# A change to a kernel

A Trainium2 kernel in Tile. Each change is traced through the code before it is run; then its result is given, and at the end why.

## The inputs

From the reference program:

~~~python
D_MODEL = 1024
BATCH = 1
SEQ = 1024
DEPTH = 1
MLA_HEADS = 8
MLA_Q_LORA = 256
MLA_KV_LORA = 128
MLA_NOPE_DIM = 64
MLA_ROPE_DIM = 32
MLA_V_DIM = 64
ROPE_THETA = 10000.0
Q_BLOCK = 128
SC_DIM = 256
SC_WIDTH = 3
SSD_HEADS = 4
SSD_HEAD_DIM = 64
SSD_GROUPS = 2
SSD_STATE = 128
SSD_CONV_WIDTH = 4
SSD_CHUNK = 128
FFN_DIM = 2816
FFN_CONV_WIDTH = 3
NORM_EPS = 1e-6
MLA_QK_DIM = MLA_NOPE_DIM + MLA_ROPE_DIM
MLA_OUT = MLA_HEADS * MLA_V_DIM
SSD_DIM = SSD_HEADS * SSD_HEAD_DIM
SSD_CONV_DIM = SSD_DIM + 2 * SSD_GROUPS * SSD_STATE
SSD_IN = SSD_DIM + SSD_CONV_DIM + SSD_HEADS
IN_WIDTHS = (MLA_Q_LORA, MLA_KV_LORA, MLA_ROPE_DIM, SC_DIM, SC_DIM, SC_DIM, SSD_IN)
IN_SPLITS = tuple(int(v) for v in np.cumsum(IN_WIDTHS)[:-1])
D_IN = sum(IN_WIDTHS)
D_MIX = MLA_OUT + SC_DIM + SSD_DIM
kernel_name = "hybrid_mla_shortconv_ssd_convffn"
~~~

The reference program's inputs, by name, type and shape:

~~~text
x: float32 [1, 1024, 1024]
positions: int32 [1, 1024]
norm_mix_pre: float32 [1, 1024]
norm_mix_post: float32 [1, 1024]
norm_ffn_pre: float32 [1, 1024]
norm_ffn_post: float32 [1, 1024]
w_in: float32 [1, 1024, 2212]
mla_q_norm: float32 [1, 256]
mla_w_q_up: float32 [1, 256, 768]
mla_kv_norm: float32 [1, 128]
mla_w_kv_up: float32 [1, 128, 1024]
sc_conv_w: float32 [1, 3, 256]
ssd_conv_w: float32 [1, 4, 768]
ssd_conv_b: float32 [1, 768]
ssd_dt_bias: float32 [1, 4]
ssd_a_log: float32 [1, 4]
ssd_d: float32 [1, 4]
ssd_norm: float32 [1, 256]
w_out: float32 [1, 1024, 1024]
ffn_w_up: float32 [1, 1024, 5632]
ffn_conv_w: float32 [1, 3, 5632]
ffn_conv_b: float32 [1, 5632]
ffn_w_down: float32 [1, 2816, 1024]
~~~

## The kernel

This version passes the check below. Parts that the changes do not touch are left out, as marked.

~~~python
import math
from contextlib import ExitStack
import concourse.bass as bass
import concourse.tile as tile
from concourse import mybir
from concourse._compat import with_exitstack
F32 = mybir.dt.float32
F32R = mybir.dt.float32r
BF16 = mybir.dt.bfloat16
I32 = mybir.dt.int32
AF = mybir.ActivationFunctionType
ALU = mybir.AluOpType
PSUM = bass.MemoryType.PSUM
DRAM = bass.MemoryType.DRAM
D = 1024
T = 1024
H = 8
# ... lines 18 to 21 left out
FFN = 2816
# ... lines 23 to 26 left out
NT = T // 128
NJ = FFN // 128
# ... lines 29 to 37 left out
def trunk(ctx: ExitStack, tc: tile.TileContext, x, xt, pos, cp, cst, amask, gains, wqkv, win, wqn, wqr, wkn,
          wv, wout, wup, wdn, out):
    nc = tc.nc
    pe, act, dve, pool, sp = nc.tensor, nc.scalar, nc.vector, nc.gpsimd, nc.sync
    def newpool(stack, name, bufs=1, **kw):
        if kw.get("space") is not DRAM:
            kw.setdefault("reuse_waits", "tile")
        return stack.enter_context(tc.tile_pool(name=name, bufs=bufs, **kw))
    const = newpool(ctx, "const")
    small = newpool(ctx, "small")
    wst = newpool(ctx, "wst")
# ... lines 49 to 61 left out
    def load_raw(src, w=1024):
        if more and more[2] % 3 == 2:
            raw = more[0].tile([128, 1024], F32, name="xraw")
        else:
            raw = wst.tile([128, 1024], F32, name="raw", bufs=2)
        if more:
            more[2] += 1
        sp.dma_start(out=raw[:, 0:w], in_=src)
        return raw
    more = []
    def split_w(raw, w=1024, eng=None):
        if more and more[1] % 4 == 3:
            hi = more[0].tile([128, 1024], F32R, name="xhi")
            lo = more[0].tile([128, 1024], F32R, name="xlo")
        else:
            hi = wst.tile([128, 1024], F32R, name="whi", bufs=3)
            lo = wst.tile([128, 1024], F32R, name="wlo", bufs=3)
# ... lines 79 to 81 left out
        (eng or pool).tensor_tensor(out=lo[:, 0:w], in0=raw[:, 0:w], in1=hi[:, 0:w].bitcast(F32), op=ALU.subtract)
        return hi, lo
    def load_w(src, w=1024):
        return split_w(load_raw(src, w), w)
    def mm3(ps, ah, al, bh, bl, start, stop):
        pe.matmul(ps, ah, bh, start=start, stop=False)
        pe.matmul(ps, ah, bl, start=False, stop=False)
        return pe.matmul(ps, al, bh, start=False, stop=stop)
    def rsqrt(sp_, v, n, tag, bufs=2):
# ... lines 91 to 102 left out
    def rsqrt_act(sp_, v, n, tag, bufs=2):
        y = sp_.tile([128, n], F32, name=tag + "_y", bufs=bufs)
        t = sp_.tile([128, n], F32, name=tag + "_t", bufs=bufs)
        act.activation(t, v, AF.Sqrt)
        dve.reciprocal(out=y, in_=t)
        dve.tensor_tensor(out=t, in0=y, in1=y, op=ALU.mult)
        dve.scalar_tensor_tensor(out=t, in0=t, scalar=-0.5, in1=v, op0=ALU.mult, op1=ALU.mult)
        dve.scalar_tensor_tensor(out=y, in0=t, scalar=1.5, in1=y, op0=ALU.add, op1=ALU.mult)
        return y
# ... lines 112 to 123 left out
    def bank(tag="sk"):
# ... lines 125 to 138 left out
    def mean_square(t):
        xk = st1.tile([128, D], F32, name="xk", bufs=4)
        junk = st1.tile([128, D], BF16, name="junk", bufs=1)
        sp.dma_start(out=xk, in_=x[t * 128:(t + 1) * 128, :])
        act.activation(junk, xk, AF.Square, accum_out=x_ss[:, t:t + 1])
# ... lines 144 to 163 left out
        act.activation(hs, ang, AF.Sin, scale=0.5)
# ... lines 165 to 167 left out
    with ExitStack() as g0:
        st = newpool(g0, "st0")
# ... lines 170 to 173 left out
        for _ in range(10):
# ... lines 175 to 218 left out
        sp.dma_start(out=dr, in_=sb)
        sp.dma_start(out=dst, in_=dr.rearrange("a b -> (a b)").partition_broadcast(dst.shape[0]))
    col_to_rows(rx, NT, small, rB, "rx")
    with ExitStack() as g2:
        st = newpool(g2, "st2")
# ... lines 224 to 229 left out
        sp.dma_start(out=rope_d, in_=tb)
        jk = st.tile([128, 256], BF16, name="jk")
# ... lines 232 to 235 left out
        v2 = st.tile([128, 2, NT], F32, name="v2")
# ... lines 237 to 251 left out
        for i in range(3):
            g = par("qn", i) if i < 2 else par("kvn")
            for hf in range(2):
# ... lines 255 to 260 left out
                dh, dl = qkvT[i][:, 0, ts], qkvT[i][:, 1, ts]
# ... lines 262 to 269 left out
        lo, hi = slice(0, 16), slice(16, 32)
        for a_, b_, op in ((lo, hi, ALU.subtract), (hi, lo, ALU.add)):
# ... lines 272 to 282 left out
        sp.dma_start(out=krope_d, in_=ks.bitcast(F32))
# ... lines 284 to 288 left out
    xp = newpool(a, "xp")
    xbc = [xp.tile([128, 2, T], F32, name=f"xbc{i}") for i in range(3)]
    marks = []
    def in_tile(src, after=None):
# ... lines 293 to 312 left out
    s_ = al.tile([128, 32], F32, name="s_")
    s2 = al.tile([128, 32], F32, name="s2")
# ... lines 315 to 342 left out
    sp.dma_start(out=acs_d.rearrange("c h l -> (c h) l"), in_=acr)
    for i in range(6):
        u = in_tile(win[i], last_sq if i == 2 else None)
        if i == 1:
            tc.add_manual_dep(first_tr.ins, marks[2].ins.name,
                              mybir.DependencyInfo(mybir.DependencyClass.NoSync, mybir.DependencyReason.DATA),
                              reason="the norms of c_q and c_kv take that long")
        acc = ut.tile([128, T], F32, name="acc", bufs=1)
        act.activation(acc, u, AF.Identity, scale=par("sdw", i * 4 + 3), bias=par("sdb", i))
# ... lines 352 to 356 left out
    with ExitStack() as g4:
        st = newpool(g4, "st4")
# ... lines 359 to 366 left out
        for hf in range(2):
            ts = slice(hf * 512, (hf + 1) * 512)
            pp = [bank(), bank()]
            for j in range(2):
                cs = slice(j * 128, (j + 1) * 128)
                for k in range(2):
                    mm3(pp[j], whv[:, k, cs], wlv[:, k, cs], qT[k][:, 0, ts], qT[k][:, 1, ts], k == 0, k == 1)
            for j in range(2):
                t1 = st.tile([128, 512], F32, name="t1", bufs=2)
                t2 = st.tile([128, 512], F32, name="t2", bufs=1)
# ... lines 377 to 381 left out
                dve.tensor_tensor(out=qr[:, 1, :], in0=t1, in1=qr[:, 0, :].bitcast(F32), op=ALU.subtract)
                sp.dma_start(out=qrope_d[j, :, :, ts], in_=qr.bitcast(F32))
    ss = ExitStack()
# ... lines 385 to 389 left out
    for c in range(NT):
        cs = slice(c * 128, (c + 1) * 128)
        aB = sd.tile([128, 4, 128], F32, name="aB", bufs=2)
        sp.dma_start(out=aB, in_=acs_d[c].rearrange("h l -> (h l)").partition_broadcast(128))
# ... lines 394 to 396 left out
        for h in range(4):
            dve.scalar_tensor_tensor(out=dg[:, h, :], in0=aB[:, h, :], scalar=acs[:, c * 4 + h:c * 4 + h + 1],
                                     in1=maskT, op0=ALU.subtract, op1=ALU.add)
        act.activation(dg, dg, AF.Exp)
        px = bank()
        for i in range(2):
            pe.transpose(px[:, i * 128:(i + 1) * 128], xs[:, i, cs], ident)
        for i in range(2):
            pe.transpose(px[:, 256 + i * 128:256 + (i + 1) * 128], Bm[:, i, cs], ident)
# ... lines 406 to 408 left out
        if c < NT - 1:
            bt = sd.tile([128, 256], F32, name="bt")
            act.copy(bt, px[:, 256:512])
            xe = sd.tile([128, 4, 64], F32, name="xe")
            dve.tensor_tensor(out=xe, in0=xd, in1=dg[:, :, 127:128].broadcast_to([128, 4, 64]), op=ALU.mult)
        psc = bank()
        for g in range(2):
            pe.matmul(psc[:, g * 128:(g + 1) * 128], Bm[:, g, cs], Cm[:, g, cs], start=True, stop=True)
        M = dg
        dve.tensor_tensor(out=M.rearrange("p (g r) l -> p g r l", g=2),
                          in0=psc[:, 0:256].rearrange("p (g l) -> p g l", g=2).unsqueeze(2).broadcast_to(
                              [128, 2, 2, 128]),
                          in1=dg.rearrange("p (g r) l -> p g r l", g=2), op=ALU.mult)
        if c > 0:
            Cd = sd.tile([128, 4, 128], F32, name="Cd")
            dve.tensor_tensor(out=Cd.rearrange("p (g r) l -> p g r l", g=2),
                              in0=Cm[:, :, cs].unsqueeze(2).broadcast_to([128, 2, 2, 128]),
                              in1=eB.rearrange("p (g r) l -> p g r l", g=2), op=ALU.mult)
        py = bank()
# ... lines 428 to 432 left out
        if c < NT - 1:
            pst = bank()
# ... lines 435 to 441 left out
            else:
                dve.tensor_tensor(out=new, in0=prev, in1=eB[:, :, 127:128].broadcast_to([128, 4, 64]), op=ALU.mult)
                dve.tensor_tensor(out=new, in0=new, in1=pv, op=ALU.add)
            prev = new
        for i in range(2):
            dve.scalar_tensor_tensor(out=yz[:, i, cs], in0=xs[:, i, cs], scalar=par("dsk", i),
                                     in1=py[:, i * 128:(i + 1) * 128], op0=ALU.mult, op1=ALU.add)
            dve.tensor_tensor(out=yz[:, i, cs], in0=yz[:, i, cs], in1=y[6 + i][:, cs], op=ALU.mult)
        sq = sd.tile([128, 2, 128], F32, name="sq")
        act.activation(sq, yz[:, :, cs], AF.Square)
        for i in range(2):
            pe.matmul(py[:, 256:258], sq[:, i, :], ones, start=i == 0, stop=i == 1)
        dve.tensor_scalar(out=vs[:, c:c + 1], in0=py[:, 256:257], scalar1=1.0 / 256, scalar2=EPS, op0=ALU.mult,
                          op1=ALU.add)
# ... lines 456 to 460 left out
    ss.close()
    for i in range(2):
# ... lines 463 to 465 left out
        acc = ut.tile([128, T], F32, name="acc", bufs=1)
        act.activation(acc, uc, AF.Copy, scale=par("scw", i * 3 + 2))
        taps(acc, uc, "scw", i, 3)
        ub = in_tile(win[10 + 3 * i])
        dve.tensor_tensor(out=y[4 + i], in0=acc, in1=ub, op=ALU.mult)
    a.close()
# ... lines 472 to 474 left out
    b = ExitStack()
    psb = newpool(b, "psb", bufs=2, space=PSUM)
    def sbank(tag):
        return psb.tile([128, 512], F32, name=tag, bufs={"po": 1, "pt": 3, "S": 4}[tag])
# ... lines 479 to 486 left out
    sp.dma_start(out=mstrip, in_=amask)
    for i in range(2):
        sp.dma_start(out=Kt[i][rope0[i]:rope0[i] + ROPE].bitcast(F32), in_=krope_d)
# ... lines 490 to 495 left out
    raw = load_raw(wv, 512)
    act.copy(wvb[0], raw[:, 0:512])
    pool.tensor_tensor(out=wvb[1], in0=raw[:, 0:512], in1=wvb[0].bitcast(F32), op=ALU.subtract)
    def values(q, V, g):
        t = 2 * g
        pv = sbank("pt")
        for u in range(2):
            ts = slice((t + u) * 128, (t + u + 1) * 128)
            ds = slice(q * 256, (q + 1) * 256)
# ... lines 505 to 507 left out
        act.copy(V[:, t:t + 2, :, 0:64], pvv)
        dve.tensor_tensor(out=V[:, t:t + 2, :, 64:128], in0=pvv, in1=V[:, t:t + 2, :, 0:64].bitcast(F32),
                          op=ALU.subtract)
# ... lines 511 to 516 left out
    def first_rows(K, hf, src):
        ts = slice(hf * 512, (hf + 1) * 512)
        act.copy(K[0:64, 0, ts], src[0:64, :])
        return dve.tensor_tensor(out=K[0:64, 1, ts], in0=src[0:64, :], in1=K[0:64, 0, ts].bitcast(F32),
                                 op=ALU.subtract)
    def project(pr):
        cs = slice(pr * 128, (pr + 1) * 128)
# ... lines 524 to 526 left out
        for hf in range(2):
            ts = slice(hf * 512, (hf + 1) * 512)
            pk = sbank("S")
            mm3(pk, wkh[:, cs], wkl[:, cs], kvT[:, 0, ts], kvT[:, 1, ts], True, True)
            if pr:
                act.copy(kst[:, ts], pk)
            else:
                first_rows(Kt[0], hf, pk)
                rest.append((kst, ts, pk))
        for hf in range(2):
            ts = slice(hf * 512, (hf + 1) * 512)
            pq_ = sbank("S")
            for k in range(2):
                mm3(pq_, wqh[:, k, cs], wql[:, k, cs], qT[k][:, 0, ts], qT[k][:, 1, ts], k == 0, k == 1)
            if pr:
                act.copy(qst[:, ts], pq_)
            else:
                last = first_rows(Qt[0], hf, pq_)
                rest.append((qst, ts, pq_))
        for dst, ts, ps in rest:
            (dve.tensor_copy if dst is qst else act.copy)(dst[64:128, ts], ps[64:128, :])
        stage[pr] = kst, qst
        return None if pr else last
    def prepare(h):
        pr, eo = divmod(h, 2)
        if eo == 0:
            last = project(pr)
        K, Q = Kt[eo], Qt[eo]
        rows = slice(eo * 64, eo * 64 + 64)
        for dst, src in ((K, stage[pr][0]), (Q, stage[pr][1])) if h else ():
            pool.tensor_copy(dst[rows, 0, :], src[rows, :])
            last = pool.tensor_tensor(out=dst[rows, 1, :], in0=src[rows, :], in1=dst[rows, 0, :].bitcast(F32),
                                      op=ALU.subtract)
        for j in range(2):
            r0 = rope0[eo] + 16 * j
            sp.dma_start(out=Q[r0:r0 + 16].bitcast(F32), in_=qrope_d[j, 16 * h:16 * (h + 1)])
        return last
    def a8(own):
        return own.tile([128, 4, 512], F32R, name="a8", bufs=3 if own is keep else 11)
    ysp = {}
    def split_y(tp, kh, own):
        ts = slice(tp * 256, (tp + 1) * 256)
        w_ = ysp[tp, kh] = a8(own)
        for k in range(4):
            act.copy(w_[:, k, 0:256], y[4 * kh + k][:, ts])
            dve.tensor_tensor(out=w_[:, k, 256:512], in0=y[4 * kh + k][:, ts], in1=w_[:, k, 0:256].bitcast(F32),
                              op=ALU.subtract)
    def scores(h, g):
# ... lines 575 to 578 left out
        for jj in range(2):
            j = 2 * g + jj
            n = (j + 1) * 128
            qs = slice(j * 128, (j + 1) * 128)
            p = wk_.tile([128, T], F32, name="P", bufs=7)
            first = n if n <= 512 else min(512, n - 256)
            for c, (c0, e_) in enumerate(((0, first), (first, n - first))[:1 + wide]):
                S = sbank("S")
                w = max(256, e_)
                last_score[0] = mm3(S[:, 0:w], Q[:, 0, qs], Q[:, 1, qs], K[:, 0, c0:c0 + w], K[:, 1, c0:c0 + w], True, True)
                dve.tensor_tensor_reduce(out=p[:, c0:c0 + e_], in0=S[:, 0:e_],
                                         in1=mstrip[:, T - n + c0:T - n + c0 + e_], scale=1.0, scalar=-3e38,
                                         op0=ALU.add, op1=ALU.max, accum_out=m[:, 2 * c + jj:2 * c + jj + 1])
            P.append(p)
# ... lines 593 to 596 left out
        for jj in range(2):
            j = 2 * g + jj
            n = (j + 1) * 128
            last_exp[0] = act.activation(P[jj][:, 0:n], P[jj][:, 0:n], AF.Exp, scale=SCALE, bias=m[:, jj:jj + 1],
                                         accum_out=lsum[:, h, j:j + 1])
        return P
    def transposed(P, g, kk):
        pt = sbank("pt")
        if kk == g:
# ... lines 606 to 610 left out
            sl = slice(128, 512)
            parts = ((2 * g, 256), (2 * g + 1, 0))
        else:
# ... lines 614 to 620 left out
            sl = slice(0, 512)
            parts = ((2 * kk, 0), (2 * kk + 1, 256))
        act.copy(pth[:, sl], pt[:, sl])
        dve.tensor_tensor(out=ptl[:, sl], in0=pt[:, sl], in1=pth[:, sl].bitcast(F32), op=ALU.subtract)
        return pth, ptl, parts
    def weighted(h, g, kk, V, pth, ptl, parts):
        last = orders[h == H - 1].index(g) % 2
        if not last and kk == 0:
            po[0] = sbank("po")
        o = po[0][:, (g % 2) * 256:(g % 2 + 1) * 256]
        for z, (kb, c0) in enumerate(parts):
            pe.matmul(o, V[:, kb, h % 4, :], pth[:, c0:c0 + 256], start=kk == 0 and z == 0, stop=False)
            pe.matmul(o, V[:, kb, h % 4, :], ptl[:, c0:c0 + 256], start=False, stop=kk == g and z == 1)
        if last and kk == g:
# ... lines 635 to 637 left out
            act.copy(tmp, po[0][64:128, :])
            dve.tensor_tensor(out=y[pr][eo * 64:eo * 64 + 64, G * 512:(G + 1) * 512], in0=po[0][0:64, :], in1=tmp,
                              op=ALU.add)
            if eo and G == (h < H - 1):
                normalise(pr)
    def normalise(pr):
        if pr == 3:
            raw = [load_raw(wout[k]) for k in (4, 5)]
            with tc.issue_after(prepared.ins):
                for k in (4, 5):
                    wk[k] = split_w(raw[k - 4])
# ... lines 649 to 657 left out
        rows_out[0] = sp.dma_start(out=ld.rearrange("a (j q) -> (a j) q", q=128), in_=lr)
        lB = wk_.tile([128, T], F32, name="lB")
        for eo in range(2):
            spread[0] = sp.dma_start(out=lB[eo * 64:(eo + 1) * 64, :], in_=ld[eo].partition_broadcast(64))
# ... lines 662 to 667 left out
    def drain(n):
        while len(queue) > n:
            weighted(*queue.pop(0))
    prepared = prepare(0)
    orders = (0, 1, 2, 3), (3, 2, 1, 0)
    steps = [(h, g) for h in range(H) for g in orders[h == H - 1]]
    ahead = [scores(*steps[i]) for i in range(1)]
    for i, (h, g) in enumerate(steps):
        if i % 4 == 0:
            if h % 4 == 0:
# ... lines 678 to 681 left out
                with tc.issue_after(last_score[0].ins):
# ... lines 683 to 686 left out
        if i + 1 < len(steps):
            ahead.append(scores(*steps[i + 1]))
        P = ahead.pop(0)
        for kk in range(g + 1):
            queue.append((h, g, kk, V, *transposed(P, g, kk)))
            drain(2)
    drain(0)
    b.close()
    ac = newpool(acts, "ac", bufs=11)
    more.extend((newpool(acts, "wx"), 2, 0))
    cpool = ExitStack()
    psc = newpool(cpool, "psc", space=PSUM)
    def cbank():
        return psc.tile([128, 512], F32, name="cb", bufs=6)
    x2_d = dram.tile([T, D], F32, name="x2_d")
    cw = ExitStack()
    split_y(1, 1, ac)
    split_y(3, 1, ac)
    with tc.issue_after(rows_out[0].ins), tc.issue_after(last_exp[0].ins):
        wk[6] = load_w(wout[6])
    with tc.issue_after(spread[0].ins):
# ... lines 708 to 710 left out
    ypool_s.close()
    rs_ = ExitStack()
# ... lines 713 to 715 left out
    gpost = cgp.tile([128, D], F32, name="gpost")
    sp.dma_start(out=gpost, in_=gains[0].partition_broadcast(128))
    cwk = newpool(cw, "cwk")
    gpre = cwk.tile([128, D], F32, name="gpre")
    sp.dma_start(out=gpre, in_=gains[1].partition_broadcast(128))
    ops = {"11": [a8(ac), a8(ac)], "21": [a8(ac), a8(ac)]}
    hrow = [None] * NT
    H0, H1 = slice(0, 512), slice(512, 1024)
    def put(nm, src, t):
        if nm not in ops:
            own = {"T2": (keep, keep), "22": (keep, ac)}.get(nm, (ac, ac))
            ops[nm] = [a8(o_) for o_ in own]
        ts = slice((t % 4) * 128, (t % 4 + 1) * 128)
        pt = psc.tile([128, 512], F32, name="tp", bufs=2)
        for q in range(4):
            pe.transpose(pt[:, q * 128:(q + 1) * 128], src[:, q * 128:(q + 1) * 128], ident)
        hA, hB = ops[nm]
        ptv = pt.rearrange("p (k t) -> p k t", k=4)
        act.copy(hA[:, :, ts], ptv)
        dve.tensor_tensor(out=hB[:, :, ts], in0=ptv, in1=hA[:, :, ts].bitcast(F32), op=ALU.subtract)
    def sum_put(nm, t, eng, late=False):
        h0, h1 = hrow[t - 4], hrow[t]
        if nm == "22":
            put(nm, h1[:, H1], t)
            return
        if nm == "T1":
            dst, a_, b_ = h1[:, H0], h1[:, H0], h0[:, H0]
        elif nm == "T2":
            dst, a_, b_ = h1[:, H0], h1[:, H1], h1[:, H0]
        elif nm == "T3":
            dst, a_, b_ = h0[:, H0], h1[:, H0], h0[:, H0]
        else:
            dst = cwk.tile([128, 512], F32, name="t4", bufs=2) if t < 6 else h0[:, H1]
            a_, b_ = h0[:, H1], h1[:, H0]
        eng.tensor_tensor(out=dst, in0=a_, in1=b_, op=ALU.subtract)
        if late:
            return dst
        put(nm, dst, t)
    korder = ((4, 5, 6, 7, 0, 1, 2, 3), (1, 2, 3, 0, 7, 6, 5, 4), (6, 5, 4, 7, 0, 1, 2, 3))
    def out_weights(g):
        r = {k: wk[k] for k in korder[g][:3 if g else 4]}
        for k in korder[g][len(r):]:
            r[k] = split_w(load_raw(wout[k]), eng=dve if k % 2 or not g else pool)
# ... lines 759 to 761 left out
    def out_products(g, grp, ws):
        po = [[cbank(), cbank()] for _ in grp]
        for ki, k in enumerate(korder[g]):
            wh, wl = ws[k]
            for i, t in enumerate(grp):
                w_ = ysp[t // 2, k // 4][:, k % 4, :]
                c0 = (t % 2) * 128
                for dh in range(2):
                    ds = slice(dh * 512, (dh + 1) * 512)
                    mm3(po[i][dh], w_[:, c0:c0 + 128], w_[:, 256 + c0:384 + c0], wh[:, ds], wl[:, ds], ki == 0, ki == 7)
        return po
    def load_x(grp):
        r = []
        for t in grp:
            for dh in range(2):
                xk = cxk.tile([128, 512], F32, name="xk", bufs=5)
                act.dma_start(out=xk, in_=x[t * 128:(t + 1) * 128, dh * 512:(dh + 1) * 512])
                r.append(xk)
        return r
    def norms(grp, po, xks):
        jk = cwk.tile([128, 512], BF16, name="jk2")
        n = len(grp)
        def mean(ss):
            v = cwk.tile([128, 3], F32, name="v1", bufs=2)
            dve.tensor_tensor(out=v[:, 0:n], in0=ss[:, 0:n, 0], in1=ss[:, 0:n, 1], op=ALU.add)
            dve.tensor_scalar(out=v[:, 0:n], in0=v[:, 0:n], scalar1=1.0 / D, scalar2=EPS, op0=ALU.mult, op1=ALU.add)
            return rsqrt_act(cwk, v[:, 0:n], n, f"rn{n}")
        ss1 = cwk.tile([128, 3, 2], F32, name="ss1", bufs=2)
        ss2 = cwk.tile([128, 3, 2], F32, name="ss2", bufs=2)
        for i, t in enumerate(grp):
            if t in (0, 4, 6, 7):
                m = cwk.tile([128, D], F32, name="mxa", bufs=2)
            elif t in (1, 5):
                m = cmr.tile([128, D], F32, name="mxb", bufs=2)
            else:
                m = cwk.tile([128, D], F32, name="mxc", bufs=2)
            hrow[t] = m
            for dh in range(2):
                ds = slice(dh * 512, (dh + 1) * 512)
                act.activation(jk, po[i][dh], AF.Square, accum_out=ss1[:, i, dh:dh + 1])
                dve.tensor_tensor(out=m[:, ds], in0=po[i][dh], in1=gpost[:, ds], op=ALU.mult)
        r1 = mean(ss1)
        for i, t in enumerate(grp):
            m = hrow[t]
            for dh in range(2):
                ds = slice(dh * 512, (dh + 1) * 512)
                dve.scalar_tensor_tensor(out=m[:, ds], in0=m[:, ds], scalar=r1[:, i:i + 1], in1=xks[2 * i + dh],
                                         op0=ALU.mult, op1=ALU.add)
                act.activation(jk, m[:, ds], AF.Square, accum_out=ss2[:, i, dh:dh + 1])
            act.dma_start(out=x2_d[t * 128:(t + 1) * 128, :], in_=m)
        r2 = mean(ss2)
        for c_ in (H0, H1):
            for i, t in enumerate(grp):
                m = hrow[t][:, c_]
                dve.scalar_tensor_tensor(out=m, in0=m, scalar=r2[:, i:i + 1], in1=gpre[:, c_], op0=ALU.mult,
                                         op1=ALU.mult)
                if t < 4:
                    put("11" if c_ is H0 else "21", m, t)
    grps = ((0, 1, 4), (5, 2, 3), (6, 7))
    with tc.issue_after(spread[0].ins), tc.issue_after(last_exp[0].ins):
        ws = out_weights(0)
    po = out_products(0, grps[0], ws)
    xks = load_x(grps[0])
    ws = out_weights(1)
    norms(grps[0], po, xks)
# ... lines 827 to 829 left out
    xks = load_x(grps[1])
# ... lines 831 to 834 left out
    norms(grps[1], po, xks)
# ... lines 836 to 841 left out
    xks = load_x(grps[2])
    g_d = dram.tile([NJ, 128, T], F32, name="g_d")
    NE = 3
    fr = ExitStack()
    def half(w, c):
        return [v_[:, c].rearrange("p (k c) -> p k c", k=4) for v_ in w]
    def first_weights(j, rg):
        ta = split_w(rg)
        return {"11": half(ta, H0), "12": half(ta, H1)}
    wts = [first_weights(j, load_raw(wup[j])) for j in range(NE)]
    norms(grps[2], po, xks)
    rs_.close()
    fa = newpool(fr, "fa", side="right")
    fb = newpool(fr, "fb", side="right")
    fu = newpool(fr, "fu", side="right")
    def sab_weights(w, rg, ru, eng):
        sab = fa.tile([128, 1024], F32, name="sab")
        eng.tensor_tensor(out=sab[:, H0], in0=ru[:, H0], in1=ru[:, H1], op=ALU.add)
        eng.tensor_tensor(out=sab[:, H1], in0=sab[:, H0], in1=rg[:, H0], op=ALU.subtract)
        tb = split_w(sab, eng=dve if w is wts[2] else pool)
        w.update({"S1": half(tb, H0), "S2": half(tb, H1)})
        return sab
    def scd_weights(w, rg, ru, sab=None):
        scd = fb.tile([128, 1024], F32, name="scd")
        if sab is None:
            dve.tensor_tensor(out=scd[:, H0], in0=ru[:, H0], in1=ru[:, H1], op=ALU.add)
            dve.tensor_tensor(out=scd[:, H1], in0=scd[:, H0], in1=rg[:, H0], op=ALU.subtract)
            sab = scd
        dve.tensor_tensor(out=scd[:, H0], in0=rg[:, H0], in1=ru[:, H0], op=ALU.subtract)
        dve.tensor_tensor(out=scd[:, H1], in0=rg[:, H1], in1=sab[:, H1], op=ALU.subtract)
        tc_ = split_w(scd, eng=dve if w is wts[2] else pool)
        dh_ = ft.tile([128, 512], F32R, name="a22h", bufs=2)
        dl_ = ft.tile([128, 512], F32R, name="a22l", bufs=2)
        act.copy(dh_, ru[:, H1])
        pool.tensor_tensor(out=dl_, in0=ru[:, H1], in1=dh_.bitcast(F32), op=ALU.subtract)
        w.update({"S3": half(tc_, H0), "S4": half(tc_, H1), "22": half((dh_, dl_), H0)})
    def product(ps, a_, b_, w, start, c=slice(0, 512)):
        wh, wl = w[a_]
        hA, hB = ops[b_]
        for k in range(4):
            for i, (l_, r_) in enumerate(((wh, hA), (wh, hB), (wl, hA))):
                pe.matmul(ps[:, c], l_[:, k, :], r_[:, k, c], start=start and k == 0 and i == 0,
                          stop=k == 3 and i == 2, skip_group_check=not start or c.stop - c.start < 512)
    def conv(dst, i, u):
        act.activation(dst, u, AF.Identity, scale=par("fcw", i * 3 + 2), bias=par("fcb", i))
        taps(dst, u, "fcw", i, 3)
    def pair_first(j, w, early):
        ug = fu.tile([128, T], F32, name="ug", bufs=3)
        b_ = cbank()
        product(b_, "11", "11", w, True)
        act.copy(ug[:, H0], b_)
        if not early:
            return ug, b_
        a_ = cbank()
        product(a_, "12", "21", w, True)
        dve.tensor_tensor(out=ug[:, H0], in0=a_, in1=ug[:, H0], op=ALU.add)
        return ug, b_
    def pair_s1(j, w, ug, b_, early):
        if j < NJ - 1:
            uu = ft.tile([128, T], F32, name="uu", bufs=3)
        else:
            uu = fu.tile([128, T], F32, name="ug", bufs=3)
        c_ = cbank()
        product(c_, "S1", "T1", w, True)
        act.copy(uu[:, H1], c_)
        if not early:
            pair_p2(w, ug)
        return c_, uu
    def pair_p2(w, ug):
        a_ = psc.tile([128, 512], F32, name="tp", bufs=2)
        product(a_, "12", "21", w, True)
        dve.tensor_tensor(out=ug[:, H0], in0=a_, in1=ug[:, H0], op=ALU.add)
    def pair_s2(j, w, ug, b_):
        product(b_, "S2", "T2", w, False)
        act.copy(ug[:, H1], b_)
    def pair_s3(w, b_, uu):
        product(b_, "S3", "T3", w, False)
        dve.tensor_tensor(out=uu[:, H1], in0=b_, in1=uu[:, H1], op=ALU.add)
    def pair_s4(j, w, ug, b_, c_, uu, s3=True):
        product(c_, "S4", "22", w, False)
        dve.tensor_tensor(out=ug[:, H1], in0=c_, in1=ug[:, H1], op=ALU.add)
        if s3:
# ... lines 924 to 932 stand in the diff
        act.activation(cg, cg, AF.Silu)
        conv(cu, NJ + j, uu)
        if j < NJ - 2:
            dve.tensor_tensor(out=uu, in0=cg, in1=cu, op=ALU.mult)
            sp.dma_start(out=g_d[j], in_=uu)
# ... lines 938 to 949 stand in the diff
    for j in range(NE):
        sab_weights(wts[j], *raws(j), pool if j < 2 else dve)
    for nm in ("T1", "T2", "22", "T3", "T4"):
        if nm == "T4":
            put("T4", t4, 4)
            put("T4", t5, 5)
        for t in (6, 7):
            sum_put(nm, t, dve)
    cb_ = []
    for c in (slice(0, 256), slice(256, 512)):
        if c.start:
            cw.close()
            fs = ExitStack()
            ft = newpool(fs, "ft")
        for j in range(NE):
            if c.start == 0:
                cb_.append(cbank())
            product(cb_[j], "S1", "T1", wts[j], c.start == 0, c)
        for j in range(NE):
            ug, b_ = fst[j]
            product(b_, "S2", "T2", wts[j], False, c)
            act.copy(ug[:, 512 + c.start:512 + c.stop], b_[:, c])
    cu_ = []
    for j in range(NE):
        uu = ft.tile([128, T], F32, name="uu", bufs=3)
        act.copy(uu[:, H1], cb_[j])
        cu_.append((cb_[j], uu))
    for j in range(NE):
        scd_weights(wts[j], *raws(j))
        pair_s4(j, wts[j], *fst[j], *cu_[j])
        if j:
            pair_end(j - 1, wts[j - 1], *fst[j - 1], *cu_[j - 1])
    def weights(j):
        rg, ru = raws(j)
# ... lines 984 to 1011 stand in the diff
        if j < NJ - 1:
            wts.append(weights(j + 1))
        if j == NJ - 1:
            cu_.append(pair_s1(j, wts[j], *fst[j], True))
            pair_s3(wts[j], fst[j][1], cu_[j][1])
        if j >= NE:
            pair_s4(j, wts[j], *fst[j], *cu_[j], j < NJ - 1)
        if j < NJ - 1:
# ... lines 1020 to 1188 stand in the diff
def _layout(i):
    import numpy as np
    f = np.float32
    L = {}
    x = np.asarray(i["x"])[0]
    L["x"] = x
    L["xt"] = x.T.reshape(KD, 128, T)
    L["pos"] = np.asarray(i["positions"])[0].reshape(NT, 128).T
    cp = np.zeros((128, NCP), f)
    def put(name, arr, at=0):
        c = _COLS[name] + at
        cp[:, c:c + arr.shape[1]] = arr
    def cols(v):
        return np.asarray(v).reshape(-1, 128).T
    put("gmix", cols(i["norm_mix_pre"][0]))
    for name, key, n, w in (("scw", "sc_conv_w", 2, 3), ("sdw", "ssd_conv_w", 6, 4), ("fcw", "ffn_conv_w", 44, 3)):
        put(name, np.asarray(i[key])[0].reshape(w, n, 128).transpose(2, 1, 0).reshape(128, n * w))
    put("sdb", cols(i["ssd_conv_b"][0]))
    put("fcb", cols(i["ffn_conv_b"][0]))
    put("qn", cols(i["mla_q_norm"][0]))
    put("kvn", cols(i["mla_kv_norm"][0]))
    put("sdn", cols(i["ssd_norm"][0]))
    put("dsk", cols(np.repeat(np.asarray(i["ssd_d"])[0], 64)))
    put("dtb", np.broadcast_to(np.asarray(i["ssd_dt_bias"])[0], (128, 4)))
    put("alog", np.broadcast_to(np.asarray(i["ssd_a_log"])[0], (128, 4)))
    inv = (1.0 / (10000.0 ** (np.arange(0, ROPE, 2, dtype=np.float64) / ROPE))).astype(f)
    put("invf", np.broadcast_to(inv, (128, 16)))
    L["cp"] = cp
    r = np.arange(128)
    low = r[:, None] > r[None, :]
    L["cst"] = np.concatenate([np.eye(128, dtype=f), np.where(low, 0.0, 1.0).astype(f),
                               np.where(low, NEG, 0.0).astype(f)], axis=1)
    L["amask"] = np.concatenate([np.zeros((128, T - 128), f), np.where(low.T, NEG, 0.0).astype(f)], axis=1)
    L["gains"] = np.stack([np.asarray(i[k])[0] for k in ("norm_mix_post", "norm_ffn_pre", "norm_ffn_post")])
    w = np.asarray(i["w_in"])[0]
    L["wqkv"] = np.concatenate([w[:, 0:416], w[:, 2208:2212]], axis=1).reshape(KD, 128, NQ)
    def ctile(m):
        k = m.shape[0] // 128
        return m.reshape(k, 128, m.shape[1]).transpose(1, 0, 2).reshape(128, k * m.shape[1])
    starts = [1440 + 128 * j for j in range(6)] + [1184, 1312]
    for j in range(2):
        starts += [672 + 128 * j, 928 + 128 * j, 416 + 128 * j]
    L["win"] = np.stack([ctile(w[:, s:s + 128]) for s in starts])
    wq = np.asarray(i["mla_w_q_up"])[0].reshape(256, H, QK)
    L["wqn"] = ctile(wq[:, :, :NOPE].reshape(256, 512))
    L["wqr"] = ctile(np.concatenate([wq[:, :, NOPE:NOPE + 16].reshape(256, 128),
                                     wq[:, :, NOPE + 16:].reshape(256, 128)], axis=1))
    wkv = np.asarray(i["mla_w_kv_up"])[0].reshape(128, H, NOPE + VD)
    L["wkn"] = wkv[:, :, :NOPE].reshape(128, 512)
    L["wv"] = wkv[:, :, NOPE:].reshape(128, 512)
    L["wout"] = np.asarray(i["w_out"])[0].reshape(8, 128, D)
    wu = np.asarray(i["ffn_w_up"])[0]
    L["wup"] = wu.reshape(KD, 128, 2 * NJ, 128).transpose(2, 1, 0, 3).reshape(2 * NJ, 128, 1024)
    L["wdn"] = np.asarray(i["ffn_w_down"])[0].reshape(NJ, 128, D)
    return {k: np.ascontiguousarray(L[k]) for k in _INS}
def kernel(**inputs):
# ... lines 1245 to 1250 left out
    o = nc.dram_tensor("out_0", (T, D), F32, kind="ExternalOutput").ap()
# ... lines 1252 to 1254 left out
    return r.results[0]["out_0"].reshape(1, T, D)
~~~

## The check

Each version is built for the chip and then run in the instruction-level simulator with its race detector on. The run must end, and the outputs must be finite and agree with the reference within bounds. A version can fail by a data race, a semaphore race, a deadlock, NaN or inf, wrong values, a read of memory that it has not written, or a refusal by the build. The simulator fills memory that was never written with NaN and refuses most reads of bytes that still belong to an earlier tile. Tile gives a tile its slot at its first write; tiles of one tag take their slots in the order in which the code first writes them, while other ready work may be reordered; a deadlock over slots is found when the kernel is built. The race detector takes semaphore waits and drains, with what follows from them, as order. Queue order serves between TensorE's matmuls and transposes, except in the row-tile case below; on another engine it does not order a compute instruction's write after an earlier compute instruction's read, whatever the distance. It also counts as data races, when nothing orders them, two engines on one PSUM bank and 32-partition quadrant, reads included; two matmuls from different row tiles of one tiling mode into one bank and quadrant; and two Pool instructions in which different Q7 cores both read or both write the same 16 partitions, the cores being counted from each operand's start partition. A wait on an engine's compute instruction covers its earlier compute instructions. Most reads of SBUF or PSUM bytes last written under another tensor's name are refused, padding included.

## Change 1, to the kernel above

~~~diff
--- before.py
+++ after.py
@@ -924,9 +924,9 @@
             pair_s3(w, b_, uu)
     def pair_end(j, w, ug, b_, c_, uu):
         product(b_, "22", "T4", w, False)
-        copied[0] = act.copy(uu[:, H0], b_)
         if j == NJ - 1:
             return
+        act.copy(uu[:, H0], b_)
         gate(j, ug, uu, ft.tile([128, T], F32, name="cg"), ft.tile([128, T], F32, name="cu"))
     def gate(j, ug, uu, cg, cu):
         conv(cg, j, ug)
@@ -938,12 +938,7 @@
         else:
             dve.tensor_tensor(out=ug, in0=cg, in1=cu, op=ALU.mult)
             late_g.append((j, ug))
-    copied = [None]
     late_g = []
-    def write_late(after):
-        j, g = late_g.pop(0)
-        with tc.issue_after(after.ins):
-            sp.dma_start(out=g_d[j], in_=g)
     def raws(j):
         return load_raw(wup[j]), load_raw(wup[NJ + j])
     fst = [pair_first(j, wts[j], True) for j in range(NE)]
@@ -984,28 +979,6 @@
         w = first_weights(j, rg)
         scd_weights(w, rg, ru, sab_weights(w, rg, ru, dve))
         return w
-    nst = 0
-    last_split = [None, None, None]
-    def operands(g, w):
-        nonlocal nst
-        if nst % 7 >= 3:
-            hi = dk.tile([128, 1024], F32R, name="oh", bufs=4)
-            lo = dk.tile([128, 1024], F32R, name="ol", bufs=4)
-        else:
-            hi = wst.tile([128, 1024], F32R, name="whi", bufs=3)
-            lo = wst.tile([128, 1024], F32R, name="wlo", bufs=3)
-        nst += 1
-        act.copy(hi[:, H0], g)
-        last_split[1] = dve.tensor_tensor(out=lo[:, H0], in0=g, in1=hi[:, H0].bitcast(F32), op=ALU.subtract)
-        last_split[0] = act.copy(hi[:, H1], w)
-        last_split[2] = pool.tensor_tensor(out=lo[:, H1], in0=w, in1=hi[:, H1].bitcast(F32), op=ALU.subtract)
-        return hi, lo
-    def queued(really=True):
-        stack = ExitStack()
-        if really:
-            for i_ in list(last_split):
-                stack.enter_context(tc.issue_after(i_.ins))
-        return stack
     for j in range(NE - 1, NJ):
         if j >= NE:
             pair_s2(j, wts[j], *fst[j])
@@ -1020,169 +993,234 @@
             fst.append(pair_first(j + 1, wts[j + 1], j == NJ - 2))
         if j < NJ - 2:
             cu_.append(pair_s1(j + 1, wts[j + 1], *fst[j + 1], False))
-        if j == NJ - 1:
-            ready = operands(load_raw(g_d[0])[:, H0], load_raw(wdn[0])[:, H0])
         pair_end(j, wts[j], *fst[j], *cu_[j])
-    last_pair = (NJ - 1, fst[-1][0], cu_[-1][1], fa.tile([128, T], F32, name="sab"), fb.tile([128, T], F32, name="scd"))
-    cpool.close()
+    last = (NJ - 1, fst[-1][0], cu_[-1][1])
+    cgs = [fa.tile([128, T], F32, name="sab"), fb.tile([128, T], F32, name="scd")]
+    b_last = fst[-1][1]
     fs.close()
+    by_hand = ExitStack()
+    by_hand.enter_context(tc.manual_schedule(engines={pe.engine, act.engine, dve.engine}))
+    SUB, ADD = ALU.subtract, ALU.add
+    def low(eng, lo, src, hi):
+        eng.tensor_tensor(out=lo, in0=src, in1=hi.bitcast(F32), op=ALU.subtract)
+    def ew(eng, dst, a_, b_, op):
+        eng.tensor_tensor(out=dst, in0=a_, in1=b_, op=op)
     acts.close()
     more.clear()
     ds_ = ExitStack()
-    psd = newpool(ds_, "psd", bufs=4, space=PSUM)
-    st_ = newpool(ds_, "st", bufs=4)
-    w2_ = newpool(ds_, "w2", bufs=4)
-    gw = newpool(ds_, "gw", bufs=4)
+    dka = newpool(ds_, "dka", bufs=2)
+    xp = {i: newpool(ds_, f"x{i}p", bufs=6) for i in (3, 4, 2, 1)}
     ab = newpool(ds_, "ab")
-    dk = newpool(ds_, "dk")
+    dkb = newpool(ds_, "dkb")
     acc = [ab.tile([128, D], F32, name=f"acc{t}") for t in range(NT)]
-    ssd_ = dk.tile([128, NT, 2], F32, name="ssd")
-    def tok(ps, t, o, start, stop, more_=False):
+    X = {}
+    def load_x(i, p_):
+        x_ = X[i, p_] = xp[i].tile([128, 1024], F32, name=f"x{i}")
+        r_, c_ = 2 * p_ + (i in (2, 4)), H1 if i > 2 else H0
+        sp.dma_start(out=x_[:, H0], in_=g_d[r_][:, c_])
+        return sp.dma_start(out=x_[:, H1], in_=wdn[r_][:, H0 if i < 3 else H1])
+    def store_late(ld_):
+        j, g = late_g.pop(0)
+        with tc.issue_after(ld_.ins):
+            sp.dma_start(out=g_d[j], in_=g)
+    nsplit = 0
+    def slot(extra=None):
+        nonlocal nsplit
+        if extra is not None:
+            return [xp[extra].tile([128, 1024], F32, name=f"x{extra}").bitcast(F32R) for _ in range(2)]
+        i = nsplit % 6
+        nsplit += 1
+        if i < 3:
+            return wst.tile([128, 1024], F32R, name="whi", bufs=3), wst.tile([128, 1024], F32R, name="wlo", bufs=3)
+        pl = dka if i < 5 else dkb
+        return pl.tile([128, 1024], F32R, name="oh"), pl.tile([128, 1024], F32R, name="ol")
+    def split(src, extra=None):
+        o = slot(extra)
+        act.copy(o[0], src)
+        low(dve, o[1], src, o[0])
+        return o
+    O = {}
+    def load_next(i, p_):
+        if p_ in chunks[0]:
+            load_x(i, p_ + n0)
+            if p_ == chunks[0][-1] and p_ + 1 + n0 in chunks[1]:
+                load_x(i, p_ + 1 + n0)
+    def s1t1(p_):
+        y_ = X["s", p_] = wst.tile([128, 1024], F32, name="raw", bufs=2)
+        ew(dve, y_[:, H0], X[3, p_][:, H0], X[4, p_][:, H0], ADD)
+        ew(dve, y_[:, H1], X[3, p_][:, H1], X[1, p_][:, H1], SUB)
+    def s3t3(p_):
+        ew(dve, X[3, p_][:, H0], X[1, p_][:, H0], X[3, p_][:, H0], SUB)
+        ew(dve, X[3, p_][:, H1], X[4, p_][:, H1], X[3, p_][:, H1], SUB)
+    def s2t2(p_):
+        ew(dve, X[1, p_][:, H0], X[4, p_][:, H0], X[3, p_][:, H0], SUB)
+        ew(dve, X[1, p_][:, H1], X[1, p_][:, H1], X[3, p_][:, H1], ADD)
+    def s4t4(p_):
+        ew(dve, X[2, p_], X[2, p_], X[1, p_], SUB)
+        load_next(1, p_)
+    SRC = {"P2": ((2, 0), (2, 0)), "P1": ((1, 0), (1, 0)), "P5": (("s", 1), ("s", 1)), "P6": ((1, 1), (1, 1)),
+           "P7": ((3, 1), (3, 1)), "P3": ((2, 1), (4, 0)), "P4": ((4, 0), (2, 1))}
+    SUMS = {"P5": s1t1, "P7": s3t3, "P6": s2t2, "P3": s4t4}
+    def tok(ps, t, ol, or_, start, stop, more_):
         ts = slice(t * 128, (t + 1) * 128)
-        hi, lo = o
-        for i, (l_, r_) in enumerate(((hi, hi), (hi, lo), (lo, hi))):
+        for i, (l_, r_) in enumerate(((ol[0], or_[0]), (ol[0], or_[1]), (ol[1], or_[0]))):
             pe.matmul(ps[t], l_[:, ts], r_[:, H1], start=start and i == 0, stop=stop and i == 2,
                       skip_group_check=more_)
+    chunks = (range(0, 5), range(5, 11))
+    steps = []
+    for ch in chunks:
+        ps_ = list(ch)
+        a0, z0 = ps_[0], ps_[-1]
+        steps += [("c", "P2", p_) for p_ in ps_] + [("b", "P1", p_) for p_ in ps_]
+        for p_ in ps_:
+            two = [("c", "P5", p_), ("b", "P6", p_)]
+            steps += two[::-1] if p_ == z0 else two
+        steps += [("b", "P7", p_) for p_ in ps_]
+        if ch is chunks[-1]:
+            steps += [("c", "P3", p_) for p_ in ps_]
+        else:
+            for p_ in ps_:
+                steps += [("c", "P3", p_), ("b", "P4", p_)]
+    at = {(q_, p_): k for k, (_, q_, p_) in enumerate(steps)}
+    n0 = len(chunks[0])
+    units = []
+    for k, (_, q_, p_) in enumerate(steps):
+        for s_ in SRC[q_]:
+            u_ = s_ + (p_,)
+            if u_ not in [v[0] for v in units]:
+                units.append((u_, k))
+    before = {}
+    def do(k, f, *a_):
+        before.setdefault(max(k, 0), []).append((f, a_))
+    for ci, ch in enumerate(chunks):
+        k0 = at["P2", ch[0]]
+        n = len(ch)
+        for i, p_ in enumerate(ch):
+            lead = k0 + 3 * i + (2 if ci == 0 else -4)
+            do(lead, s1t1, p_)
+            do(lead + 1, s3t3, p_)
+            do(max(lead + 2, at["P1", p_] - 3), s2t2, p_)
+            do(at["P7", ch[0]] + (i - 5 if ci else 2 * i - 1), s4t4, p_)
+    LEAD = 4
+    if True:
+        for i in (2, 1):
+            for p_ in chunks[0]:
+                ld_ = load_x(i, p_)
+        store_late(ld_)
+        for p_ in chunks[0]:
+            load_x(3, p_)
+            load_x(4, p_)
+    nu = 0
+    fin = None
+    xk = {}
+    def prepare_to(k):
+        nonlocal nu
+        while nu < len(units) and units[nu][1] <= k + (LEAD if units[nu][1] < at["P3", chunks[-1][0]] else 7):
+            (i, v, p_), k_ = units[nu]
+            extra = None
+            if k_ >= at["P3", chunks[-1][0]]:
+                m = nu - (len(units) - 12)
+                extra = 1 if m < 3 else 3 if m < 6 else None
+            O[i, v, p_] = split(X[i, p_], extra)
+            nu += 1
+            if (i, v) in ((2, 1), (3, 1), (4, 0)):
+                load_next(i, p_)
     def gather(ps, t, row, c, copy):
         dst = acc[row + t][:, c]
         if copy:
             act.copy(dst, ps[t])
         else:
-            dve.tensor_tensor(out=dst, in0=ps[t], in1=dst, op=ALU.add)
-    def squares(t, dh):
+            ew(dve, dst, ps[t], dst, ADD)
+    def squares(t, c):
         jk = fin.tile([128, 512], BF16, name="fjk")
-        act.activation(jk, acc[t][:, dh], AF.Square, accum_out=ssd_[:, t, dh is H1:(dh is H1) + 1])
-        pool.tensor_tensor(out=acc[t][:, dh], in0=acc[t][:, dh], in1=gfin[:, dh], op=ALU.mult)
+        act.activation(jk, acc[t][:, c], AF.Square, accum_out=ssd_[:, t, c is H1:(c is H1) + 1])
+    def gained(t, c):
+        ew(dve, acc[t][:, c], acc[t][:, c], gfin[:, c], ALU.mult)
     def load_x2(t):
-        xk = fin.tile([128, D], F32, name="fx", bufs=4)
-        sp.dma_start(out=xk, in_=x2_d[t * 128:(t + 1) * 128, :])
-        return xk
-    def final(ts, xks):
-        n = len(ts)
-        sl = slice(ts[0], ts[0] + n)
-        v = dk.tile([128, 4], F32, name="fv", bufs=2)[:, 0:n]
-        dve.tensor_tensor(out=v, in0=ssd_[:, sl, 0], in1=ssd_[:, sl, 1], op=ALU.add)
+        xk[t] = fin.tile([128, D], F32, name="fx", bufs=3)
+        sp.dma_start(out=xk[t], in_=x2_d[t * 128:(t + 1) * 128, :])
+    def scales(t, n=1):
+        v = fin.tile([128, 4], F32, name="fv", bufs=2)[:, 0:n]
+        ew(dve, v, ssd_[:, t:t + n, 0], ssd_[:, t:t + n, 1], ADD)
         dve.tensor_scalar(out=v, in0=v, scalar1=1.0 / D, scalar2=EPS, op0=ALU.mult, op1=ALU.add)
-        r = rsqrt_act(dk, v, n, f"fr{n}")
-        for i, t in enumerate(ts):
-            for c in (H1, H0):
-                if c is H1 and t in (4, 5):
-                    act.activation(acc[t][:, c], acc[t][:, c], AF.Copy, scale=r[:, i:i + 1])
-                    pool.tensor_tensor(out=acc[t][:, c], in0=acc[t][:, c], in1=xks[i][:, c], op=ALU.add)
-                else:
-                    dve.scalar_tensor_tensor(out=acc[t][:, c], in0=acc[t][:, c], scalar=r[:, i:i + 1],
-                                             in1=xks[i][:, c], op0=ALU.mult, op1=ALU.add)
-                (act if c is H0 else sp).dma_start(out=out[t * 128:(t + 1) * 128, c], in_=acc[t][:, c])
-    def run(ps, src, start, row, c, copy, ready=()):
-        n = len(src)
-        for i, gw in enumerate(src):
-            o = ready[i] if i < len(ready) else operands(*gw)
-            if i == 2 and len(ready) and copied:
-                tc.add_manual_dep(copied.pop().ins, last_split[0].ins.name,
-                                  mybir.DependencyInfo(mybir.DependencyClass.NoSync, mybir.DependencyReason.DATA),
-                                  reason="the first operands come before the end of the up projection")
-            for t in range(4):
-                tok(ps, t, o, start and i == 0, i == n - 1, not start)
-        if row is not None:
-            gathers(ps, row, c, copy)
-    def gathers(ps, row, c, copy):
+        return rsqrt_act(fin, v, n, f"fr{n}")
+    def finish(t, r, cs):
+        for c in cs:
+            dve.scalar_tensor_tensor(out=acc[t][:, c], in0=acc[t][:, c], scalar=r, in1=xk[t][:, c], op0=ALU.mult,
+                                     op1=ALU.add)
+            (act if c is H0 else sp).dma_start(out=out[t * 128:(t + 1) * 128, c], in_=acc[t][:, c])
+    prepare_to(-2)
+    act.copy(last[2][:, H0], b_last)
+    cpool.close()
+    psb_ = newpool(ds_, "psb", bufs=4, space=PSUM)
+    psc_ = newpool(ds_, "psc", bufs=4, space=PSUM)
+    bank = {}
+    for k, (bk_, q_, p_) in enumerate(steps):
+        ci = p_ >= n0
+        ch = chunks[ci]
+        for f, a_ in before.get(k, ()):
+            f(*a_)
+        prepare_to(k)
+        first = (p_ == ch[0]) and q_ in ("P2", "P1", "P5")
+        if first:
+            pool_ = psb_ if bk_ == "b" else psc_
+            bank[bk_] = [pool_.tile([128, 512], F32, name="p" + bk_) for _ in range(4)]
+        ps = bank[bk_]
+        stop = p_ == ch[-1]
+        (i, v), (i2, v2) = SRC[q_]
         for t in range(4):
-            gather(ps, t, row, c, copy)
-    def ew(eng, dst, a_, b_, op):
-        eng.tensor_tensor(out=dst, in0=a_, in1=b_, op=op)
-    def load_pairs(ch):
-        g1, w1, g2, w2 = {}, {}, {}, {}
-        for p_ in ch:
-            for r_, nm in ((g1, "g1"), (g2, "g2"), (w1, "w1"), (w2, "w2")):
-                r_[p_] = (w2_ if nm == "w2" else gw).tile([128, 1024], F32, name=nm)
-        for p_ in ch:
-            sp.dma_start(out=g1[p_], in_=g_d[2 * p_])
-            ld_ = sp.dma_start(out=w1[p_], in_=wdn[2 * p_])
-        if late_g:
-            write_late(ld_)
-        for p_ in ch:
-            sp.dma_start(out=g2[p_], in_=g_d[2 * p_ + 1])
-            ld_ = sp.dma_start(out=w2[p_], in_=wdn[2 * p_ + 1])
-        return g1, w1, g2, w2, ld_
-    def four(tag):
-        return [psd.tile([128, 512], F32, name=tag) for _ in range(4)]
-    SUB, ADD = ALU.subtract, ALU.add
-    chunks = (range(0, 3), range(3, 7), range(7, 11))
-    nxt = load_pairs(chunks[0])
-    for ci, ch in enumerate(chunks):
-        g1, w1, g2, w2, ld_ = nxt
-        first, last = ci == 0, ci == len(chunks) - 1
-        b_ = four("pb")
-        run(b_, [(g1[p_][:, H0], w1[p_][:, H0]) for p_ in ch], True, 0, H0, first,
-            [ready] if first else ())
-        for p_ in ch:
-            ew(pool, g1[p_][:, H1], g1[p_][:, H0], g1[p_][:, H1], SUB)
-            ew(dve, w1[p_][:, H1], w2[p_][:, H1], w1[p_][:, H1], SUB)
-        run(four("pc"), [(g2[p_][:, H0], w2[p_][:, H0]) for p_ in ch], True, 0, H0, False)
-        if last:
-            sp.dma_start(out=gfin, in_=gains[2].partition_broadcast(128))
-            for t in range(4):
-                squares(t, H0)
-        c_ = four("pc")
-        s2, t2 = {}, {}
-        for p_ in ch:
-            s2[p_] = st_.tile([128, 512], F32, name="s2")
-            t2[p_] = st_.tile([128, 512], F32, name="t2")
-            with queued(first and p_ == ch[0]):
-                ew(dve, s2[p_], g2[p_][:, H1], g1[p_][:, H1], SUB)
-                ew(dve, t2[p_], w1[p_][:, H1], w1[p_][:, H0], ADD)
-                o6 = operands(s2[p_], t2[p_])
-            ew(dve, g1[p_][:, H0], s2[p_], g1[p_][:, H0], ADD)
-            ew(dve, w1[p_][:, H0], w2[p_][:, H1], t2[p_], SUB)
-            o5 = operands(g1[p_][:, H0], w1[p_][:, H0])
-            for ps, o in ((b_, o6), (c_, o5))[::-1 if p_ == ch[-1] else 1]:
+            tok(ps, t, O[i, v, p_], O[i2, v2, p_], first, stop, q_ not in ("P2", "P1", "P5"))
+        if stop:
+            for row, c in {"P2": ((0, H0),), "P1": ((0, H0),), "P6": ((0, H1),), "P5": ((4, H1),), "P7": ((4, H1),),
+                           "P3": ((0, H1),), "P4": ((4, H0),)}[q_]:
                 for t in range(4):
-                    tok(ps, t, o, ps is c_ and p_ == ch[0], p_ == ch[-1], ps is b_)
-        for t in range(4):
-            gather(c_, t, 4, H1, first)
-        for t in range(4):
-            gather(b_, t, 0, H1, first)
-        src = []
-        for p_ in ch:
-            with queued():
-                ew(dve, g2[p_][:, H0], g2[p_][:, H0], s2[p_], SUB)
-            src.append((g2[p_][:, H0], w2[p_][:, H1]))
-        run(c_, src, False, 0, H1, False)
-        if last:
-            xks = [load_x2(t) for t in range(4)]
-            for t in range(4):
-                squares(t, H1)
-        run(b_, [(g1[p_][:, H1], w1[p_][:, H1]) for p_ in ch], False, 4, H1, False)
-        if first:
-            with queued():
-                gate(*last_pair)
-            write_late(ld_)
+                    gather(ps, t, row, c, not ci and q_ in ("P2", "P6", "P5", "P4"))
+        if not ci and q_ == "P7" and p_ == ch[0]:
+            gate(*last, *cgs)
+            ld_ = sp.dma_start(out=g_d[NJ - 1], in_=late_g.pop(0)[1])
             fr.close()
             fin = newpool(ds_, "fin")
             gfin = fin.tile([128, D], F32, name="gfin")
-        src = []
+            sp.dma_start(out=gfin, in_=gains[2].partition_broadcast(128))
+            ssd_ = fin.tile([128, NT, 2], F32, name="ssd")
+        if ci:
+            n = len(ch)
+            if q_ == "P6" and p_ == ch[0]:
+                for t in range(4):
+                    squares(t, H0)
+            if q_ == "P6" and p_ in ch[1:5]:
+                gained(p_ - ch[1], H0)
+            if q_ == "P3" and p_ == ch[0]:
+                for t in range(4):
+                    squares(4 + t, H1)
+                for t in range(3):
+                    load_x2(t)
+            if q_ == "P3" and p_ in ch[1:5]:
+                gained(4 + p_ - ch[1], H1)
+    ps = bank["b"]
+    for t in range(4):
+        squares(t, H1)
+    ch = chunks[-1]
+    for t in range(4):
         for p_ in ch:
-            with queued():
-                ew(dve, w2[p_][:, H0], w2[p_][:, H0], t2[p_], SUB)
-            src.append((g2[p_][:, H1], w2[p_][:, H0]))
-        if not last:
-            nxt = load_pairs(chunks[ci + 1])
-            run(b_, src, False, 4, H0, first)
-            continue
-        held = [operands(*s) for s in src]
-        final(range(4), xks)
-        xks = [load_x2(t) for t in range(4, 8)]
-        for t in range(4):
-            squares(4 + t, H1)
-        for t in range(4):
-            for i, o in enumerate(held):
-                tok(b_, t, o, False, i == len(held) - 1, True)
-            gather(b_, t, 4, H0, False)
-            squares(4 + t, H0)
-            if t == 1:
-                final([4, 5], xks[0:2])
-            elif t > 1:
-                final([4 + t], [xks[t]])
+            tok(ps, t, O[4, 0, p_], O[2, 1, p_], False, p_ == ch[-1], True)
+        if t == 0:
+            r = scales(0, 4)
+            for u in range(4):
+                gained(u, H1)
+                finish(u, r[:, u:u + 1], (H0, H1))
+                if u < 1:
+                    load_x2(3)
+            for u in (4, 5):
+                load_x2(u)
+        gather(ps, t, 4, H0, False)
+        squares(4 + t, H0)
+        gained(4 + t, H0)
+        r = scales(4 + t)
+        finish(4 + t, r, (H1, H0))
+        if t < 2:
+            load_x2(6 + t)
+    by_hand.close()
     ds_.close()
 _INS = ("x", "xt", "pos", "cp", "cst", "amask", "gains", "wqkv", "win", "wqn", "wqr", "wkn", "wv", "wout",
         "wup", "wdn")
~~~

### Trace

1. The diff, hunk by hunk.
   - `pair_end` moves the copy of `uu[:, H0]` behind the early return, and `copied` goes.
   - `write_late`, `operands`, `queued` and `last_split` go.
   - The early `operands(load_raw(g_d[0]) ...)` goes. `last`, `cgs` and `b_last` are saved instead.
   - `by_hand` enters `tc.manual_schedule` for PE, ACT and DVE.
   - Pools: `dka` (2 buffers of `oh`/`ol`), `x1`..`x4` (6 of 4 KiB each), `ab` and `dkb`. `wst` tags `whi`/`wlo` (3) and `raw` (2) are reused.
   - Seven products run over chunks `range(0, 5)` and `range(5, 11)`. Sums are issued from `before`, splits from `prepare_to`.
   - PSUM: `psb_` and `psc_`, four banks each.
   - Tail: P4 of the second chunk, norms and output.

2. The last up pair. `pair_end` returns before the copy. Later `act.copy(last[2][:, H0], b_last)` writes the same half from the same bank, before `cpool.close()`, and `gate` follows in the first P7 step. The value is the same, so this closes.

3. Algebra. `load_x` gives x1 = A11|B11, x2 = A12|B21, x3 = A21|B12, x4 = A22|B22.
   - `s1t1` makes A21+A22 and B12-B11; `s3t3` makes A11-A21 and B22-B12.
   - `s2t2` makes A22-S3 and B11+T3; `s4t4` makes A12-S2 and B21-T2.
   - Bank b adds P1, P6, P7 and P4; bank c holds P2, then P5 and P3. The gathers go to (0,H0), (0,H1), (4,H1) and (4,H0).
   - These are the four quadrants of the product, the sign of T4 being absorbed. The formulas close, provided each split sees the right stage of its tile.

4. Step numbers.
   - Chunk 0: P2 at 0-4, P1 at 5-9, then P5/P6 for p=0 at 10/11, p=1 at 12/13, p=2 at 14/15, p=3 at 16/17. For p=4 the pair is reversed: P6 at 18, P5 at 19. P7 is at 20-24, and P3/P4 at 25-34.
   - Chunk 1: P2 at 35-40, P1 at 41-46, P5/P6 from 47 (p=5 at 47/48, p=6 at 49/50), p=10 reversed at 57/58. P7 is at 59-64, P3 at 65-70.

5. PSUM banks. Four `pb` and four `pc` tiles fill eight banks. The P5 tiles reuse the P2 slots after `gather` has read them at P2's last trip. The P1 tiles of chunk 1 reuse b after the P4 gather of step 34. Each group's first matmul has start set, and each bank is its own tile, so no group clears another's bits. The Trainium skill's PSUM page says that a `first_mm` matmul clears the bits of its whole bank in the written quadrants; no two groups share a bank here.

6. Is every split placed after the sum that it needs? `prepare_to(k)` takes units with step <= k+4, or k+7 for the last twelve units, after `before[k]` has run.
   - Chunk 0: `s2t2` comes at 4+3i, that is 4, 7, 10, 13, 16. Unit (1,1,p) is split at 7, 9, 11, 13, and for p=4 (step 18) at 14.
   - p=3 just fits, as `before[13]` runs first. For p=4, the split at 14 precedes `s2t2(4)` at 16.
   - So O[1,1,4] holds A11|B11 where P6 needs S2|T2. Wrong values would follow if the kernel ran.
   - Unit (1,0,p) is split at 1+p, before `s2t2`, so P1 is right. Chunk 1 splits (1,1) at 44+2i against `s2t2` at 38, 39, 40, 42, 45, 48, which is right.

7. Do the operand slots hold? `slot` cycles through six pairs. With a lead of four steps about five units are live through the single-unit phases, and P3/P4 takes two units per two steps. The last twelve units take six x1 tiles, six x3 tiles and the six pairs. That closes on count.

8. Does the `raw` tag hold? `X["s", p_] = wst.tile([128, 1024], F32, name="raw", bufs=2)` gives two slots, each freed by the split of ("s",1,p): `act.copy(o[0], src)` and `low(dve, o[1], src, o[0])`.
   - Chunk 0: `s1t1` at 2, 5, 8, 11, 14; splits at 6, 8, 10, 12, 15. The third tile at 8 needs the first, split at 6. The fourth at 11 needs the split at 8. The fifth at 14 needs the split at 10. This closes.
   - Chunk 1: lead = 35+3i-4, so `s1t1` for p=5, 6, 7 is issued at 31, 34, 37. The splits are due at step 47+2i less 4: 43 for p=5, 45 for p=6.
   - At 37, `s1t1(7)` writes a third `raw` tile while both earlier ones await their splits at 43 and 45.

9. Can DVE get past that write? `s1t1` and `low` both run on DVE, and `by_hand.enter_context(tc.manual_schedule(engines={pe.engine, act.engine, dve.engine}))` puts DVE in the order written. `s1t1(7)` at 37 waits for the slot of X["s",5]. That slot is released only after `low` at 43, behind `s1t1(7)` on the same queue. `by_hand.close()` comes only at the end, so the range covers it. Other slots cannot help, since the tag has two buffers. This is a cycle over a slot, independent of timing.

10. Do the x loads add anything? Chunk 0 takes five of six slots. `load_next` asks for the next tile after the last split or `s4t4` of the old one: x1 from 19+2i, x3 from 16+p, x2 and x4 from 21+2p. All come before their readers at 31 and later, so they close.

11. Space. The new pools are 96+16+8+32 KiB, with `wst` 32 and the right-hand pools 20: 204 KiB before `const` and `small`. `fin` comes only after `fr.close()`. The tiles of `small` are left out, so the total within the last 4 KiB cannot be formed and no refusal rests on it.

12. Weighing. The `raw` cycle is certain on the written DVE order and is met while the kernel is being built. The early split of O[1,1,4] would give finite wrong values, but only in a run that the cycle prevents. The forecast is a deadlock over the `raw` slots at `s1t1(7)`, with wrong values next if DVE work could be reordered.

Verdict before the run: it deadlocks (chance of passing: 3 in 100).

### Result

The version deadlocked.

~~~text
DeadlockException: Deadlock detected!
Tile fx_9776 (needed by I-9777, InstDMACopy from kernel.py::1141) is waiting for a slot of tag 'fx' (without tag= or offset=, a tile's tag is its name) of pool 'fin' (bufs=3); all of that tag's slots are held by fx_9661, fx_9663, fx_9665.
Tile raw_9083 (needed by I-9084, InstTensorTensor from kernel.py::1007) is waiting for a slot of tag 'raw' (without tag= or offset=, a tile's tag is its name) of pool 'wst' (bufs=2); all of that tag's slots are held by raw_8965, raw_9022.
Tile oh_9208 (needed by I-9210, InstTensorCopy from kernel.py::1039) is waiting for a slot of tag 'oh' (without tag= or offset=, a tile's tag is its name) of pool 'dkb' (bufs=1); all of that tag's slots are held by oh_9086.
If the tiles on a line above must be live at the same time, raise bufs= for their tag or give some of them another tag.
  line 1290, in kernel: with tile.TileContext(nc) as tc:
~~~

## Trying a fix

Steps 8 and 9 found it: `raw_9083` is the third chunk-1 tile, `s1t1(7)`; `raw_8965` and `raw_9022` are those of p=5 and 6, unsplit. The `fx` and `oh` lines are likely knock-on waits. The same `lead` line causes step 6's early split of O[1,1,4].

~~~diff
--- before.py
+++ after.py
@@ -1097,5 +1097,5 @@
         n = len(ch)
         for i, p_ in enumerate(ch):
-            lead = k0 + 3 * i + (2 if ci == 0 else -4)
+            lead = k0 + (5 + 2 * i if ci else 2 + min(3 * i, 10))
             do(lead, s1t1, p_)
             do(lead + 1, s3t3, p_)
~~~

Chunk 1 now writes `raw` at 40+2i, after the split at 39+2i that frees its slot and before its own at 43+2i, or 54 for the last. `s2t2` at 42+2i precedes the (1,1) splits at 44+2i, or 53. In chunk 0 the last sums come at 12, 13 and 14, in time for the split at 14. Operand slots keep their counts. Space, left-out lines and races behind the deadlock remain open, so passing is likely but uncertain. Chance of passing: 66 in 100.

The patched version passed the check.

The run shows that no slot deadlock is left, on `raw` or on the `fx` and `oh` tags of the message, and that the values agree. In the text before the run, the split at 39+2i exists only for p=7 to 10; p=5 and 6 take `raw` slots that chunk 0 freed at steps 12 and 15. It does not test the chunk-0 half, `2 + min(3 * i, 10)`, alone, and the patched version was not run on a chip. The patch cures the fault. It gives up head start: the chunk-1 sums begin at step 40 instead of 31. More `raw` buffers could mend the cycle too, but need space and would leave O[1,1,4].

## Why change 1 failed

The rule is that a tag with two slots can take its third first write only after an earlier tile's last use. Where that use and the third write are on one engine that is kept in written order, the use must also be written before the third write. The rule comes from the code and the message. Before the change the printed code of this phase did not hold all of DVE in written order; `queued` only put some instructions behind the last splits. The sums of this phase went in place or into `s2` and `t2` of `st_`, with `bufs=4`, for at most four pairs.

The second fault named has its own rule: a split copies the stage of its source that stands at that point of the code, so `s2t2` must be written before it. That rule was not tested by a run of its own.

On a chip. The build stops while the instructions are being ordered, so no program exists and nothing reaches a chip.

The trace in hindsight. Steps 8 and 9 decided it and hold: the third `raw` tile at 37, the first release at 43, with DVE in written order.

One number in step 6 is loose at the end of its range: "Chunk 1 splits (1,1) at 44+2i" holds for p=5 to 9, but P6 of p=10 is step 57, so its split is at 53. `s2t2` for p=10 at 48 still precedes it.

The second fault in step 6, O[1,1,4] split at 14 before `s2t2(4)` at 16, recounts correctly, but the deadlock hid it and no run showed it. In the patched version `s2t2(4)` is called at 14, ahead of `prepare_to(14)`.

To carry over. When an engine is kept in written order, list the step of each first write and each last read per tag for every chunk, and compare with `bufs`. A lead that fits the first chunk need not fit the next.
